# A change to a kernel

A Trainium2 kernel in raw Bass. Each change is traced through the code before it is run; then its result is given, and at the end why.

## The inputs

From the reference program:

~~~python
D_MODEL = 1024
BATCH = 1
SEQ = 256
DEPTH = 1
DEC_BATCH = 1
DEC_SEQ = 1024
PAST_LEN = 256
GRID_W = 64
EPS = 1e-6
D_HY = 512
HY_SHORT = 3
N_BANDS = 8
FILT_EMB = 1 + 2 * N_BANDS
FILT_HID = 64
DECAY_SLOW = -math.log(1e-2) / 1.5
DECAY_FAST = -math.log(1e-2) / 0.3
D_FN = 512
N_FN_GROUPS = 4
FN_GROUP = D_FN // N_FN_GROUPS
D_RG = 1024
N_RG_BLOCKS = 8
RG_BLOCK = D_RG // N_RG_BLOCKS
RG_CONV = 4
RG_C = 8.0
D_FF = -(-8 * D_MODEL // (3 * 256)) * 256
D_IN = 3 * D_HY + D_FN + 2 * D_RG + 3 * D_MODEL
SPLITS = (3 * D_HY, 3 * D_HY + D_FN, 3 * D_HY + D_FN + D_RG, 3 * D_HY + D_FN + 2 * D_RG)
kernel_name = 'hybrid_hyena_fnet_rglru_prefix_step'
_drawn_inputs = setup_inputs
def setup_inputs(seed: int = 0) -> dict:
    key = jax.random.key(seed)
    ks = iter(jax.random.split(key, 48))
    def nrm(shape, scale):
        return jax.random.normal(next(ks), shape, jnp.float32) * scale
    D = D_MODEL
    lam_u = jax.random.uniform(next(ks), (DEPTH, 2, D_RG), jnp.float32, 0.9, 0.999)
    return {
        'x_prompt': nrm((BATCH, SEQ, D), 1.0),
        'x_sample': nrm((DEC_BATCH, DEC_SEQ, D), 1.0),
        'c': nrm((DEC_BATCH, D), 1.0),
        'state_rglru': nrm((DEC_BATCH, DEPTH, 2, D_RG), 0.5),
        'c_ctx': nrm((D,), 1.0),
        'norm1_g': 1.0 + nrm((DEPTH, D), 0.02),
        'norm2_g': 1.0 + nrm((DEPTH, D), 0.02),
        'w_ada': nrm((DEPTH, D, 6 * D), 0.5 * D ** -0.5),
        'b_ada': nrm((DEPTH, 6 * D), 0.01),
        'w_in': nrm((DEPTH, D, D_IN), D ** -0.5),
        'hy_conv_w': nrm((DEPTH, HY_SHORT, 3 * D_HY), HY_SHORT ** -0.5),
        'hy_conv_b': nrm((DEPTH, 3 * D_HY), 0.01),
        'hy_f_w1': nrm((DEPTH, FILT_EMB, FILT_HID), FILT_EMB ** -0.5),
        'hy_f_b1': nrm((DEPTH, FILT_HID), 0.1),
        'hy_f_w2': nrm((DEPTH, FILT_HID, FILT_HID), FILT_HID ** -0.5),
        'hy_f_b2': nrm((DEPTH, FILT_HID), 0.1),
        'hy_f_w3': nrm((DEPTH, FILT_HID, 4 * D_HY), FILT_HID ** -0.5),
        'hy_f_freq': 1.0 + nrm((DEPTH, FILT_HID), 0.1),
        'hy_bias': nrm((DEPTH, 2, D_HY), 0.1),
        'w_a': nrm((DEPTH, D_HY, D), D_HY ** -0.5),
        'w_b': nrm((DEPTH, D_FN, D), D_FN ** -0.5),
        'rg_conv_w': nrm((DEPTH, RG_CONV, D_RG), RG_CONV ** -0.5),
        'rg_conv_b': nrm((DEPTH, D_RG), 0.01),
        'rg_wr': nrm((DEPTH, 2, N_RG_BLOCKS, RG_BLOCK, RG_BLOCK), RG_BLOCK ** -0.5),
        'rg_br': nrm((DEPTH, 2, D_RG), 0.01),
        'rg_wi': nrm((DEPTH, 2, N_RG_BLOCKS, RG_BLOCK, RG_BLOCK), RG_BLOCK ** -0.5),
        'rg_bi': nrm((DEPTH, 2, D_RG), 0.01),
        'rg_lam': jnp.log(lam_u) - jnp.log1p(-lam_u),
        'w_c': nrm((DEPTH, D_RG, D), D_RG ** -0.5),
        'w_o': nrm((DEPTH, D, D), D ** -0.5),
        'w_gu': nrm((DEPTH, D, 2 * D_FF), D ** -0.5),
        'w_down': nrm((DEPTH, D_FF, D), D_FF ** -0.5),
        'final_g': 1.0 + nrm((D,), 0.02),
    }
def setup_inputs(seed=0):
    import zlib
    import numpy as np
    out = dict(_drawn_inputs(seed))
    spreads = {}
    factors = {'state_rglru': 8.0,
     'norm1_g': 3.687,
     'norm2_g': 8.0,
     'rg_br': 29.325,
     'rg_bi': 26.166,
     'final_g': 7.554,
     'rg_conv_b': 6.258}
    for name, (base, spread) in spreads.items():
        noise = np.random.default_rng([zlib.crc32(name.encode()), seed]).standard_normal(out[name].shape)
        drawn = base * np.exp(spread * noise) if base else spread * noise
        out[name] = __import__('jax').numpy.asarray(drawn.astype(out[name].dtype))
    for name, factor in factors.items():
        out[name] = (out[name] * factor).astype(out[name].dtype)
    return out
~~~

## The kernel

This version passes the check below. Parts that the changes do not touch are left out, as marked.

~~~python
import math
from contextlib import ExitStack
import numpy as np
import concourse.bass as bass
from concourse import mybir
F32 = mybir.dt.float32
F32R = mybir.dt.float32r
ALU = mybir.AluOpType
ACT = mybir.ActivationFunctionType
AX_X = mybir.AxisListType.X
P = 128
D = 1024
KD = D // P
LAT, CTX = 1024, 256
T = LAT + CTX
# ... lines 16 to 21 left out
D_FF = 2816
FF = D_FF // P
# ... lines 24 to 50 left out
TILES_A, TILES_C, TILES_O = 4, 8, 8
# ... lines 52 to 54 left out
MIX_TILES = OUT_TILE0 + 2 * TILES_A + TILES_C + TILES_O
# ... lines 56 to 58 left out
UNITS = FF
HALF = 512
KH = KD // 2
DOWN_TILE0 = MIX_TILES + 2 * UNITS
N_TILES = DOWN_TILE0 + FF
DOWN_FIRST, DOWN_STEP = 2, 4
DOWN_GROUPS = [list(range(0, DOWN_FIRST))] + [list(range(d, d + DOWN_STEP)) for d in range(DOWN_FIRST, FF, DOWN_STEP)]
ACT_ROWS = 8
RAW_SLOTS = 3
# ... lines 68 to 151 left out
        for out, terms, first in ((w[i], terms_w, None), (x[i], terms_x, temp(12 + s))):
            sums.append((out, [(a, c) for a, c in terms if abs(c) > 1e-9], first))
    for k in range(4):
        for out, terms, first in sums:
# ... lines 156 to 167 left out
class Chain:
    def __init__(self, eng, sem):
        self.eng, self.sem, self.n = eng, sem, 0
# ... lines 171 to 185 left out
    def restart(self):
        self.settle()
        if self.n:
            self.eng.sem_clear(self.sem)
        self.n = 0
# ... lines 191 to 215 left out
def places(buf, width, first=0):
# ... lines 217 to 230 left out
def inverse_places(buf):
    def at(name, a=None, b=None):
        part = 0 if "re" in name else 1
        if a is not None:
            lo, hi = 2 * (a - 1) + part, 2 * (b - 1) + part
# ... lines 236 to 246 left out
def build_program(nc, dr):
    ctx = ExitStack()
    with ctx:
        def sem(name):
            return ctx.enter_context(nc.semaphore(name))
        def sb(stack, name, shape, dt=F32):
            return stack.enter_context(nc.sbuf_tensor(name, shape, dt))
        w_raw = [sb(ctx, f"w_raw{s}", [P, D]) for s in range(2)]
        w_hi = [sb(ctx, f"w_hi{s}", [P, D], F32R) for s in range(2)]
# ... lines 256 to 262 left out
        h_hi = sb(ctx, "h_hi", [P, KD, T], F32R)
        h_lo = sb(ctx, "h_lo", [P, KD, T], F32R)
# ... lines 265 to 279 left out
        banks = ctx.enter_context(nc.psum_tensor("ps", [P, 8 * 512], F32))
        ps = [banks[:, 512 * b:512 * b + 512] for b in range(8)]
# ... lines 282 to 360 left out
        x1 = sb(low_stack, "x1", [P, KD, T])
# ... lines 362 to 372 left out
        wo_first.append(sb(early, "wo_first1", [P, D], F32R))
# ... lines 374 to 376 left out
        sb(st, "under_sq_end", [P, D])
        u_st = sb(st, "u_st", [P, KD, HALF])
        t_ab = sb(st, "t_ab", [P, 2, HALF])
        sq_o = sb(st, "sq_o", [P, HALF])
        sb(st, "under_sq_first", [P, 136 + D])
        sq_first = sb(st, "sq_first", [P, HALF])
        sq_ctx = sb(st, "sq_ctx", [P, CTX])
        st.close()
# ... lines 385 to 391 stand in the diff
        sb(st, "under_u_hi", [P, D])
        u_hi, u_lo = sb(st, "u_hi", [P, D], F32R), sb(st, "u_lo", [P, D], F32R)
        s34_hi, s34_lo = sb(st, "s34_hi", [P, D], F32R), sb(st, "s34_lo", [P, D], F32R)
        s_raw = sb(st, "s_raw", [P, 2, HALF])
        p1_s = sb(st, "p1_s", [P, HALF])
        sb(st, "under_u2_s", [P, 136 + D])
        u2_s = sb(st, "u2_s", [P, HALF])
        st.close()
        st = ExitStack()
        sq_end = [sb(st, f"sq_end{s}", [P, HALF]) for s in range(2)]
        sb(st, "under_act_raw1", [P, 4 * D])
# ... lines 403 to 410 left out
        last = ExitStack()
# ... lines 412 to 420 left out
        act_v = x1[:, KD - 1, :]
        act_raw = [act_raw0, act_raw1, act_raw2]
# ... lines 423 to 426 left out
        T1 = [(h_hi[:, i, HALF:LAT], h_lo[:, i, HALF:LAT]) for i in range(KH)]
# ... lines 428 to 430 left out
        T4 = [quarter((7, 0)[i // 2], i) for i in range(KH)]
# ... lines 432 to 441 left out
        raw_in = [sem(f"raw_in{s}") for s in range(2)]
# ... lines 443 to 469 left out
        sq_ready = sem("sq_ready")
# ... lines 471 to 496 left out
        sq_summed = sem("sq_summed")
        u2_ready, h2_hi, h2_ready = sem("u2_ready"), sem("h2_hi"), sem("h2_ready")
        shift_diff = sem("shift_diff")
        b_ready, b22_hi, b22_ready = sem("b_ready"), sem("b22_hi"), sem("b22_ready")
        t1_made, t1_hi, t1_ready = sem("t1_made"), sem("t1_hi"), sem("t1_ready")
# ... lines 502 to 508 stand in the diff
        a_done, b_done, c_done, d_done = sem("a_done"), sem("b_done"), sem("c_done"), sem("d_done")
        cg_done, cu_done = sem("cg_done"), sem("cu_done")
        a_snapped, p5_snapped = sem("a_snapped"), sem("p5_snapped")
        c11_made, c12_made, c21_made, c22_made = sem("c11_made"), sem("c12_made"), sem("c21_made"), sem("c22_made")
        g0_silu, g1_silu, cg_silu = sem("g0_silu"), sem("g1_silu"), sem("cg_silu")
        cu_used = sem("cu_used")
        acts_made, acts_stored = sem("acts_made"), sem("acts_stored")
        row_stored, row_back = sem("row_stored"), sem("row_back")
        row_loaded = [sem(f"row_loaded{r}") for r in range(2)]
        act_in = [sem(f"act_in{r}") for r in range(RAW_SLOTS)]
        ahi_ready, act_ready = sem("ahi_ready"), sem("act_ready")
        down_split = sem("down_split")
        f_done = [sem(f"f_done{b}") for b in range(8)]
# ... lines 522 to 539 left out
        LAST = UNITS - 1
        LAST_GROUP = len(DOWN_GROUPS) - 1
        BANK_A, BANK_B, BANK_C, BANK_D, BANK_CG, BANK_CU = 0, 1, 2, 3, 7, 4
# ... lines 543 to 545 left out
        def down_bank(g, p, m):
            v = KD * p + m
            if g < LAST_GROUP:
                return (v + 5) % 8, 3 * g + v // 8
            return v % END_BANKS, 3 * LAST_GROUP + v // END_BANKS
# ... lines 551 to 556 left out
        def act_row(d):
            return KH + d if d < DOWN_FIRST else (d - DOWN_FIRST) % ACT_ROWS
        def split_count(d):
            return 2 * d + 2 if d < DOWN_FIRST else d + 3
# ... lines 561 to 565 left out
        def raw_z(n):
# ... lines 567 to 570 left out
            slot, nth = n % 2, 1 if n < 2 else n // 2
# ... lines 572 to 583 left out
        def _(sp):
# ... lines 585 to 775 left out
            for d, h in enumerate((h_hi, h_lo)):
                raw = h[:, 0:3, 0:HALF].bitcast(F32)
# ... lines 778 to 797 left out
        def _(pool):
# ... lines 799 to 807 left out
            def split(t, slot, hi, lo):
                pool.wait_ge(raw_in[slot % 2], t * 8 + (16 - 8 * (slot % 2)))
# ... lines 810 to 812 left out
                nc.gpsimd.tensor_tensor(lo[:], w_raw[slot % 2][:], hi[:].bitcast(F32),
                                        ALU.subtract).then_inc(split_done, 1)
# ... lines 815 to 820 left out
            def split_gates(n):
# ... lines 822 to 831 left out
                nc.gpsimd.tensor_tensor(r_lo[:], r_mats[:], r_hi[:].bitcast(F32), ALU.subtract).then_inc(r_split, 1)
# ... lines 833 to 840 left out
            for n in range(2, len(chunks)):
                t = OUT_TILE0 + n
                pool.wait_ge(*branch_done(sum(chunks[:n - 1]) - 1, 2))
                split(t, n % 2, w_hi[n % 2], w_lo[n % 2])
# ... lines 845 to 848 left out
            def halves(raw, hi, lo, made, count):
                nc.gpsimd.tensor_tensor(hi[:], raw[:], zero_col[:].to_broadcast([P, D]), ALU.add).then_inc(pool_hi, 1)
                pool.wait_ge(pool_hi, count)
                nc.gpsimd.tensor_tensor(lo[:], raw[:], hi[:].bitcast(F32), ALU.subtract).then_inc(made, 1)
            def remainder(src, hi, lo, made):
# ... lines 854 to 870 stand in the diff
                pool.wait_ge(raw_in[0], 16 * j + (raw0 + 32))
                pool.wait_ge(cg_done, j)
                halves(w_raw[0], w_hi[0], w_lo[0], g_split, 2 * j + 2)
                pool.wait_ge(s12_rounded, j + 1)
                remainder(s_flat, w_hi[1][:], w_lo[1][:], s12_split)
                pool.wait_ge(raw_in[1], 16 * j + (raw0 + 32))
                pool.wait_ge(c_done, j)
                halves(w_raw[1], u_hi, u_lo, u_split, 2 * j + 3)
                pool.wait_ge(s34_rounded, j + 1)
                remainder(s_flat, s34_hi[:], s34_lo[:], s34_split)
            for d in range(FF):
                g = group_of(d)
                if d == 0:
                    pool.wait_ge(cg_done, UNITS)
                elif d == 1:
                    pool.wait_ge(a_done, 3 * LAST + 2)
                elif g == 1:
                    pool.wait_ge(a_done, 3 * UNITS)
                else:
                    b, use = down_bank(g - 2, 2, KD - 1)
                    pool.wait_ge(f_done[b], use + 1)
                pool.wait_ge(raw_in[d % 2], raw0 + 16 * UNITS + 32 + 16 * (d // 2))
                hi, lo = down_slots(g)[d if g == 0 else (d - DOWN_FIRST) % DOWN_STEP]
                halves(w_raw[d % 2], hi, lo, down_split, 2 * UNITS + 2 + d)
        @block.tensor
        def _(pe):
# ... lines 897 to 901 left out
            def projection(use, ws, xs, cols, made=None, pieces=(0, 1, 2)):
                for b in pieces:
                    a, e, _ = PIECES[b]
                    pe.wait_ge(proj_free[b], use)
# ... lines 906 to 920 left out
            def ada_row_unit(units, it, j, slots, loads):
                out, done = mix_unit(units, it, j)
                for n, slot in enumerate(slots):
                    pe.wait_ge(ada_in[slot], loads)
# ... lines 925 to 1082 left out
            def l3_half(c, order, first, last):
                j0 = 14 * order
                t = 6 * c + (L3_TILE0 + 3 * order)
                slot = 3 * order % 2
# ... lines 1087 to 1167 left out
            def norm2_sum(p):
                a, e, _ = PIECES[p]
                b = NORM_BANKS[p]
                if p < 2:
                    pe.wait_ge(other_free[b], 12)
                pe.wait_ge(mix_free[b], out_base[b])
                pe.wait_ge(sq_summed, (KD - 1) * (p + 1))
                mm(mix(b)[:, 0:e - a], ones[:], sq_sum[p], start=True, stop=True).then_inc(mix_done[b], 1)
            for p, (a, e, _) in enumerate(PIECES):
                for i, m in enumerate(OUT_ORDER[p]):
# ... lines 1178 to 1194 left out
                    if p and i == 2 - p:
                        norm2_sum(p - 1)
            def product(bank, w, at, xs, start, done, made=None):
                for i in range(KH):
# ... lines 1199 to 1201 left out
                    ins = split_product(ps[bank][:, 0:HALF], [w[0][:, cols], w[1][:, cols]], xs[i],
                                        start and i == 0, i == KH - 1, not start)
                ins.then_inc(done, 1)
            def context_product(bank, w, done, first):
                for k in range(KD):
                    if first:
                        pe.wait_ge(h2_ready, KD + k + 1)
                    cols = slice(k * P, (k + 1) * P)
                    ins = split_product(ps[bank][:, 0:CTX], [w[0][:, cols], w[1][:, cols]],
# ... lines 1211 to 1216 stand in the diff
                    pe.wait_ge(o_free[BANK_B], 3 * KD // OUT_BANKS)
                    pe.wait_ge(h2_ready, KD)
                else:
# ... lines 1220 to 1226 stand in the diff
                    pe.wait_ge(c22_made, j)
# ... lines 1228 to 1233 stand in the diff
                product(BANK_D, W_S12, 0, T1, True, d_done, t1_ready if first else None)
# ... lines 1235 to 1246 stand in the diff
                    pe.wait_ge(c21_made, j)
                product(BANK_C, W_U, HALF, T4, True, c_done, t4_ready if first else None)
                pe.wait_ge(s34_split, j + 1)
                pe.wait_ge(p5_snapped, j + 1)
# ... lines 1251 to 1256 stand in the diff
            after_up = {BANK_A: (c22_made, UNITS), BANK_B: (c11_made, UNITS), BANK_C: (c21_made, UNITS),
                        BANK_D: (c12_made, UNITS), BANK_CG: (cg_silu, UNITS), BANK_CU: (cu_used, UNITS)}
            def down(g, p, m):
                a, e, _ = PIECES[p]
                b, use = down_bank(g, p, m)
                if use:
                    pe.wait_ge(f_free[b], use)
                elif b in after_up:
                    pe.wait_ge(*after_up[b])
                slots, ds = down_slots(g), DOWN_GROUPS[g]
                for q, d in enumerate(ds):
                    if p == 0 and m == 0:
                        pe.wait_ge(down_split, d + 1)
                        pe.wait_ge(act_ready, split_count(d))
                    ins = split_product(ps[b][:, 0:e - a], [w[:, m * P:(m + 1) * P] for w in slots[q]],
                                        [h_hi[:, act_row(d), a:e], h_lo[:, act_row(d), a:e]], q == 0,
                                        q == len(ds) - 1)
                ins.then_inc(f_done[b], 1)
# ... lines 1275 to 1301 left out
        def _(act):
# ... lines 1303 to 1310 left out
            def take_proj(use, b):
                act.wait_ge(proj_done[b], use + 1)
# ... lines 1313 to 1508 left out
            def round_z(n):
                raw, loaded, count, _ = raw_z(n)
# ... lines 1511 to 1513 left out
            def l3_pass(c, first, last):
                for order in range(2):
# ... lines 1516 to 1532 left out
                    for j in range(3):
                        src, free = take_mix(u3, c, j0 + j)
                        w = min(4, NT - 4 * j)
                        fn(ztok[:, 4 * j:4 * j + w, :].rearrange("p a c -> p (a c)"), src[:, 0:w * P],
                           ACT.Copy).then_inc(free, 1)
                    gate(1, (0, 1, 2) if first and order == 0 else (2,))
                    gate(2, (0,))
                    for j in range(6):
# ... lines 1541 to 1543 left out
                        fn(part[:, at, :], src[:].rearrange("p (a c) -> p a c", a=4), ACT.Copy).then_inc(free, 1)
                    gate(2, (1,))
                    src, free = take_mix(u3, c, j0 + 9)
                    fn(hy_y[:, 16:20, :].rearrange("p a c -> p (a c)"), src[:], ACT.Copy).then_inc(free, 1)
                    by_pair = hy_y[:, :, :].rearrange("p (f b) c -> p f (b c)", b=2)
                    for j, pair in enumerate(PAIRS):
# ... lines 1550 to 1555 left out
                        fn(by_pair[:, at:at + 3:2, :], src[:].rearrange("p (a x) -> p a x", a=2),
                           ACT.Copy).then_inc(free, 1)
# ... lines 1558 to 1560 left out
                    if not (last and order == 1):
# ... lines 1562 to 1571 left out
                    for b in range(3):
                        act.wait_ge(*branch_done(7, b))
                round_z(n)
            for b in range(3):
                act.wait_ge(*branch_done(15, b))
# ... lines 1577 to 1582 stand in the diff
                act.wait_ge(mix_done[b], out_base[b] + 1)
                fn(mix(b)[:, 0:e - a], mix(b)[:, 0:e - a], ACT.Sqrt, bias=eps[:, 0:1],
                   scale=1.0 / D).then_inc(mix_free[b], 1)
            def norm2_round(p, k):
                a, e, seq = PIECES[p]
                act.wait_ge(u2_ready, norm2_count(p, k))
                fn(h_hi[:, k, a:e], norm2_u(p, k), ACT.Identity,
                   bias=mod[:, 3 * KD + k, seq:seq + 1]).then_inc(h2_hi, 1)
# ... lines 1591 to 1593 left out
            def shift(i):
                return mod[:, 3 * KD + KH + i, 0:1]
# ... lines 1596 to 1599 left out
            def round_t1(i):
                act.wait_ge(t1_made, i + 1)
                fn(T1[i][0], u_st[:, i, :], ACT.Copy).then_inc(t1_hi, 1)
# ... lines 1603 to 1610 left out
            def round_t4(i):
                act.wait_ge(t4_made, i + 1)
                wo_free((7, 0)[i // 2])
                fn(T4[i][0], u_st[:, KH + i, :], ACT.Copy).then_inc(t4_hi, 1)
            ROUND_AT = {3: ((round_b22, 0), (round_t1, 0)), 4: ((round_b22, 1), (round_t1, 1)),
                        5: ((round_t2, 0), (round_t3, 0)), 6: ((round_t2, 1), (round_t3, 1))}
            for p, (a, e, _) in enumerate(PIECES):
# ... lines 1618 to 1626 stand in the diff
                        for k in NORM_AT.get(i, ()):
                            if k < KD:
                                norm2_round(0, k)
                    if p == 2:
                        if i == 1:
                            norm2_root(1)
                        if i == 2:
                            act.wait_ge(s12_made, 1)
                            wo_free(2)
                            own(fn(w_hi[1][:, 0:HALF], w_raw[1][:, HALF:D], ACT.Copy))
# ... lines 1637 to 1709 stand in the diff
                act.wait_ge(f_free[b], use + 1)
                if k >= 3:
                    act.wait_ge(sq3_summed, (KD - 1) * p + k - 2)
                elif k and p:
                    act.wait_ge(sq3_summed, (KD - 1) * p)
                dst = sq_end[k % 2][:, 0:e - a] if k else sq_end_sum[p]
                fn(dst, x1[:, k, a:e], ACT.Square).then_inc(sq3_ready, 1)
            def end_root(p):
                a, e, _ = PIECES[p]
                act.wait_ge(ms3_ready, p + 1)
                fn(rstd_end[:, a // 64:e // 64], END_SUM[p], ACT.Sqrt, bias=eps[:, 0:1],
                   scale=1.0 / D).then_inc(root3_ready, 1)
# ... lines 1722 to 1732 left out
            act.wait_ge(down_split, FF)
# ... lines 1734 to 1743 left out
        def _(dve):
# ... lines 1745 to 1753 left out
            def proj_taken(use):
                for b in range(3):
                    dve.wait_ge(proj_free[b], use + 1)
            dve.wait_ge(filt_in, 32)
            ts(f_bias[:, :], f_vec[:, 0:2], f_vec[:, 2:3], None, ALU.mult).then_inc(f_bias_set, 1)
            def sum_square(k):
                dve.wait_ge(sq_ready, k + 1)
# ... lines 1761 to 2057 left out
            def split_z(n):
# ... lines 2059 to 2062 left out
                if 4 <= n < 12:
                    hi, lo = h_hi[:, n - 4, :], h_lo[:, n - 4, :]
                else:
                    hi, lo = z2_hi[:, n % 12, :], z2_lo[:, n % 12, :]
# ... lines 2067 to 2159 left out
            tt(vec[:, DIFF:DIFF + KH], mod[:, 3 * KD + KH:4 * KD, 0], mod[:, 3 * KD:3 * KD + KH, 0],
               ALU.subtract).then_inc(shift_diff, 1)
            def add_square(p, i):
                a, e, _ = PIECES[p]
                dve.wait_ge(sq_ready, KD * (p + 1) + i + 1)
                if p or i > 1:
                    dve.wait_ge(sq_summed, (KD - 1) * p + i - 1)
                tt(sq_sum[p], sq_sum[p], sq_o[:, 0:e - a], ALU.add).then_inc(sq_summed, 1)
            def norm2_root(p):
                a, e, _ = PIECES[p]
                b = NORM_BANKS[p]
                dve.wait_ge(mix_free[b], out_base[b] + 1)
                own(nc.vector.reciprocal(mix(b)[:, 0:e - a], mix(b)[:, 0:e - a]))
            def norm2_part(p, k):
                a, e, seq = PIECES[p]
                if k < KD:
                    if p and k >= 2:
                        dve.wait_ge(h2_ready, norm2_count(p, k - 2))
                    stt(norm2_u(p, k), x1[:, k, a:e], norm_a[:, k, seq:seq + 1],
                        mix(NORM_BANKS[p])[:, 0:e - a], ALU.mult, ALU.mult).then_inc(u2_ready, 1)
                if k:
                    dve.wait_ge(h2_hi, norm2_count(p, k - 1))
                    stt(h_lo[:, k - 1, a:e], norm2_u(p, k - 1), mod[:, 3 * KD + k - 1, seq:seq + 1],
                        h_hi[:, k - 1, a:e].bitcast(F32), ALU.add, ALU.subtract).then_inc(h2_ready, 1)
            def shift(i):
                return mod[:, 3 * KD + KH + i, 0:1]
            def scaled(out, k):
                return stt(out, x1[:, k, HALF:LAT], norm_a[:, k, 0:1], mix(NORM_BANKS[1])[:, 0:HALF],
                           ALU.mult, ALU.mult)
            def make_first(i):
                a, b = t_ab[:, i % 2, :], half_b[i % 2]
                if i >= 2:
                    dve.wait_ge(t3_ready, i - 1)
                own.add(scaled(a, i))
                scaled(b, KH + i).then_inc(b_ready, 1)
                own.settle()
                tt(u_st[:, i, :], a, u_st[:, i, :], ALU.subtract).then_inc(t1_made, 1)
                dve.wait_ge(b_ready, i + 1)
                dve.wait_ge(t1_made, i + 1)
                tt(a, b, a, ALU.subtract).then_inc(t3_made, 1)
            def make_second(i):
# ... lines 2201 to 2208 stand in the diff
                tt(u_st[:, KH + i, :], u_st[:, KH + i, :], b, ALU.subtract).then_inc(t4_made, 1)
            def make_third(i):
                dve.wait_ge(t2_hi, i + 1)
                stt(T2[i][1], half_b[i % 2], shift(i), T2[i][0].bitcast(F32), ALU.add,
                    ALU.subtract).then_inc(t2_ready, 1)
# ... lines 2214 to 2232 stand in the diff
            def make_s34():
# ... lines 2234 to 2240 stand in the diff
                    b = v % OUT_BANKS
                    dve.wait_ge(x_loaded[m], 32)
# ... lines 2243 to 2251 stand in the diff
                            norm2_root(0)
                        for k in NORM_AT.get(i, ()):
                            norm2_part(0, k)
                    if p == 2:
# ... lines 2256 to 2297 stand in the diff
                dve.wait_ge(p5_snapped, j + 1)
                dve.wait_ge(a_snapped, 3 * j + 3)
                tt(act_v[:, HALF:LAT], ps[BANK_A][:, 0:HALF], act_v[:, HALF:LAT], ALU.add).then_inc(c22_made, 1)
                dve.wait_ge(c_done, j + 1)
                tt(act_v[:, 0:HALF], ps[BANK_C][:, 0:HALF], act_v[:, 0:HALF], ALU.add).then_inc(c21_made, 1)
                dve.wait_ge(g1_silu, j + 1)
                dve.wait_ge(c22_made, j + 1)
                tt(act_v[:, HALF:LAT], u2_s[:], act_v[:, HALF:LAT], ALU.mult).then_inc(acts_made, 1)
# ... lines 2306 to 2317 stand in the diff
                    raw = (h_hi, h_lo)[d][:, 0:3, 0:HALF].bitcast(F32)
                    two = [x[:, 0:LAT].rearrange("p (a c) -> p a c", a=2) for x in (lo, hi)]
                    dve.wait_ge(ahi_ready, split_count(d) - 1)
                    tt(two[0], raw[:, 0:2, :], two[1], ALU.subtract).then_inc(act_ready, 1)
                    dve.wait_ge(ahi_ready, split_count(d))
                    tt(lo[:, LAT:T], raw[:, 2, 0:CTX], hi[:, LAT:T], ALU.subtract).then_inc(act_ready, 1)
                else:
                    dve.wait_ge(ahi_ready, split_count(d))
                    tt(lo, act_raw[(d - DOWN_FIRST) % RAW_SLOTS][:], hi, ALU.subtract).then_inc(act_ready, 1)
            def add_down(g, p, m):
                a, e, seq = PIECES[p]
                b, use = down_bank(g, p, m)
                dve.wait_ge(f_done[b], use + 1)
                if g == 0 and p == 0 and m == KD - 1:
                    dve.wait_ge(row_back, 16)
                stt(x1[:, m, a:e], ps[b][:, 0:e - a], mod[:, 5 * KD + m, seq:seq + 1], x1[:, m, a:e],
# ... lines 2334 to 2339 stand in the diff
                    for m in range(KD):
                        add_down(g, p, m)
                        if KD * p + m in nexts:
                            act_remainder(nexts[KD * p + m])
            def add_square_end(p, k):
                dve.wait_ge(sq3_ready, KD * p + k + 1)
# ... lines 2346 to 2489 left out
~~~

## The check

Each version is built for the chip and then run in the instruction-level simulator with its race detector on. The run must end, and the outputs must be finite and agree with the reference within bounds. A version can fail by a data race, a semaphore race, a deadlock, NaN or inf, wrong values, a read of memory that it has not written, or a refusal by the build. The simulator fills memory that was never written with NaN and refuses most reads of bytes that still belong to an earlier tile.

## Change 1, to the kernel above

~~~diff
--- before.py
+++ after.py
@@ -385,7 +385,11 @@
         sq_sum = [sq_first[:, :], t_ab[:, 0, :], sq_ctx[:, :]]
         half_b = [ps[7][:, 0:HALF], ps[4][:, 0:HALF]]
         def norm2_u(p, k):
-            return u_st[:, KH + k % 2, 0:CTX] if p else u_st[:, k, :]
+            return x1[:, KD - 1, (k % 2) * CTX:(k % 2 + 1) * CTX] if p else u_st[:, k, :]
+        def sq_slot(p, i):
+            if p < 2:
+                return sq_o[:, :]
+            return sq_o[:, (i % 2) * CTX:(i % 2 + 1) * CTX]
         def norm2_count(p, k):
             return (KD if p else 0) + k + 1
         st = ExitStack()
@@ -502,7 +506,7 @@
         t2_made, t2_hi, t2_ready = sem("t2_made"), sem("t2_hi"), sem("t2_ready")
         t3_made, t3_hi, t3_ready = sem("t3_made"), sem("t3_hi"), sem("t3_ready")
         t4_made, t4_hi, t4_ready = sem("t4_made"), sem("t4_hi"), sem("t4_ready")
-        s12_made, s34_made = sem("s12_made"), sem("s34_made")
+        s12_made, s34_made, u_rounded = sem("s12_made"), sem("s34_made"), sem("u_rounded")
         s12_rounded, s34_rounded = sem("s12_rounded"), sem("s34_rounded")
         g_split, u_split, s12_split, s34_split = sem("g_split"), sem("u_split"), sem("s12_split"), sem("s34_split")
         pool_hi = sem("pool_hi")
@@ -854,17 +858,50 @@
                 nc.gpsimd.tensor_tensor(lo, src, hi.bitcast(F32), ALU.subtract).then_inc(made, 1)
             s_flat = s_raw[:, :, :].rearrange("p a c -> p (a c)")
             raw0 = 8 * MIX_TILES
+            def add_square_ctx(i):
+                pool.wait_ge(sq_ready, KD * 3 + i + 1)
+                if i > 1:
+                    pool.wait_ge(sq_summed, (KD - 1) * 2 + i - 1)
+                nc.gpsimd.tensor_tensor(sq_sum[2], sq_sum[2], sq_slot(2, i), ALU.add).then_inc(sq_summed, 1)
+            def t1_remainder(i):
+                pool.wait_ge(t1_hi, i + 1)
+                nc.gpsimd.tensor_tensor(T1[i][1], u_st[:, i, :], T1[i][0].bitcast(F32),
+                                        ALU.subtract).then_inc(t1_ready, 1)
+            def t4_remainder(i):
+                pool.wait_ge(t4_hi, i + 1)
+                nc.gpsimd.tensor_tensor(T4[i][1], u_st[:, KH + i, :], T4[i][0].bitcast(F32),
+                                        ALU.subtract).then_inc(t4_ready, 1)
             v = 2 * KD + OUT_ORDER[2].index(1)
             pool.wait_ge(o_done[v % OUT_BANKS], v // OUT_BANKS + 1)
             pool.wait_ge(raw_in[0], raw0 + 16)
             halves(w_raw[0], w_hi[0], w_lo[0], g_split, 1)
+            pool.wait_ge(raw_in[1], raw0 + 16)
+            nc.gpsimd.tensor_tensor(w_raw[1][:, HALF:D], w_raw[1][:, 0:HALF], w_raw[1][:, HALF:D],
+                                    ALU.add).then_inc(pool_hi, 1)
+            pool.wait_ge(pool_hi, 2)
+            pool.wait_ge(g_split, 1)
+            nc.gpsimd.tensor_tensor(w_raw[0][:, 0:HALF], w_raw[1][:, HALF:D], w_raw[0][:, 0:HALF],
+                                    ALU.subtract).then_inc(s12_made, 1)
+            for i in range(1, 4):
+                add_square_ctx(i)
             pool.wait_ge(s12_rounded, 1)
             remainder(w_raw[1][:, HALF:D], w_hi[1][:, 0:HALF], w_lo[1][:, 0:HALF], pool_hi)
-            pool.wait_ge(pool_hi, 2)
+            pool.wait_ge(pool_hi, 3)
             remainder(w_raw[0][:, 0:HALF], w_hi[1][:, HALF:D], w_lo[1][:, HALF:D], s12_split)
-            pool.wait_ge(raw_in[1], raw0 + 32)
-            pool.wait_ge(t2_made, KH)
-            halves(w_raw[1], u_hi, u_lo, u_split, 3)
+            add_square_ctx(4)
+            t1_remainder(0)
+            add_square_ctx(5)
+            t1_remainder(1)
+            add_square_ctx(6)
+            add_square_ctx(7)
+            t4_remainder(0)
+            t4_remainder(1)
+            t1_remainder(2)
+            t1_remainder(3)
+            t4_remainder(2)
+            t4_remainder(3)
+            pool.wait_ge(u_rounded, 1)
+            remainder(w_raw[1][:], u_hi[:], u_lo[:], u_split)
             pool.wait_ge(s34_rounded, 1)
             remainder(s_flat, s34_hi[:], s34_lo[:], s34_split)
             with pool.Fori(1, UNITS) as j:
@@ -1211,6 +1248,14 @@
                                         [h_hi[:, k, LAT:T], h_lo[:, k, LAT:T]], k == 0, k == KD - 1)
                 ins.then_inc(done, 1)
             W_G, W_U, W_S12, W_S34 = (w_hi[0], w_lo[0]), (u_hi, u_lo), (w_hi[1], w_lo[1]), (s34_hi, s34_lo)
+            def context(j, first=False):
+                if not first:
+                    pe.wait_ge(cg_silu, j)
+                context_product(BANK_CG, W_G, cg_done, first)
+                pe.wait_ge(u_split, j + 1)
+                if not first:
+                    pe.wait_ge(cu_used, j)
+                context_product(BANK_CU, W_U, cu_done, False)
             def up_unit(j, first=False):
                 pe.wait_ge(g_split, j + 1)
                 if first:
@@ -1220,7 +1265,6 @@
                     pe.wait_ge(c11_made, j)
                 product(BANK_B, W_G, HALF, B21, True, b_done)
                 if first:
-                    norm2_sum(2)
                     pe.wait_ge(o_free[BANK_A], 3 * KD // OUT_BANKS)
                 else:
                     pe.wait_ge(a_snapped, 3 * j)
@@ -1228,6 +1272,7 @@
                 product(BANK_A, W_G, 0, B11, True, a_done)
                 pe.wait_ge(s12_split, j + 1)
                 if first:
+                    norm2_sum(2)
                     pe.wait_ge(o_free[BANK_D], 3 * KD // OUT_BANKS)
                 else:
                     pe.wait_ge(c12_made, j)
@@ -1235,12 +1280,9 @@
                 pe.wait_ge(a_snapped, 3 * j + 1)
                 product(BANK_A, W_S12, HALF, T2, False, a_done, t2_ready if first else None)
                 if not first:
-                    pe.wait_ge(cg_silu, j)
-                context_product(BANK_CG, W_G, cg_done, first)
-                pe.wait_ge(u_split, j + 1)
-                if not first:
-                    pe.wait_ge(cu_used, j)
-                context_product(BANK_CU, W_U, cu_done, first)
+                    context(j)
+                else:
+                    pe.wait_ge(u_split, j + 1)
                 if first:
                     pe.wait_ge(o_free[BANK_C], 3 * KD // OUT_BANKS)
                 else:
@@ -1251,6 +1293,8 @@
                 product(BANK_D, W_S34, HALF, B22, False, d_done, b22_ready if first else None)
                 pe.wait_ge(a_snapped, 3 * j + 2)
                 product(BANK_A, W_S34, 0, T3, False, a_done, t3_ready if first else None)
+                if first:
+                    context(j, first)
             up_unit(0, first=True)
             with pe.Fori(1, UNITS) as j:
                 up_unit(j)
@@ -1577,6 +1621,7 @@
             for m in range(KD):
                 act.wait_ge(side_used, KD + m + 1)
                 fn(h_hi[:, m, :], x1[:, m, :], ACT.Copy).then_inc(mhi_ready, 1)
+            raw0 = 8 * MIX_TILES
             def norm2_root(p):
                 a, e, _ = PIECES[p]
                 b = NORM_BANKS[p]
@@ -1618,9 +1663,11 @@
                 for i, m in enumerate(OUT_ORDER[p]):
                     v = KD * p + i
                     act.wait_ge(o_free[v % OUT_BANKS], v // OUT_BANKS + 1)
-                    if v > 1 and i:
+                    if p < 2 and v > 1 and i:
                         act.wait_ge(sq_summed, (KD - 1) * p + i - 1)
-                    fn(sq_o[:, 0:e - a] if i else sq_sum[p], x1[:, m, a:e], ACT.Square).then_inc(sq_ready, 1)
+                    elif p == 2 and i:
+                        act.wait_ge(sq_summed, (KD - 1) * p + max(i - 2, 0))
+                    fn(sq_slot(p, i) if i else sq_sum[p], x1[:, m, a:e], ACT.Square).then_inc(sq_ready, 1)
                     if p == 1:
                         if i == min(NORM_AT):
                             norm2_root(0)
@@ -1637,73 +1684,95 @@
                             fn(w_hi[1][:, HALF:D], w_raw[0][:, 0:HALF], ACT.Copy).then_inc(s12_rounded, 1)
                         for made, k in ROUND_AT.get(i, ()):
                             made(k)
+            round_t4(0)
+            round_t4(1)
             for i in range(2, KH):
                 round_b22(i)
                 round_t1(i)
+            act.wait_ge(sq_summed, 3 * (KD - 1))
+            act.wait_ge(a_done, 1)
+            fn(p1_s[:], ps[BANK_A][:, 0:HALF], ACT.Copy).then_inc(a_snapped, 1)
+            norm2_root(2)
             for i in range(2, KH):
                 round_t2(i)
                 round_t3(i)
-            for i in range(KH):
                 round_t4(i)
-            norm2_root(2)
-            for k in range(KD):
-                norm2_round(2, k)
+            act.wait_ge(raw_in[1], raw0 + 32)
+            act.wait_ge(t1_ready, KH)
+            act.wait_ge(t2_made, KH)
+            fn(u_hi[:], w_raw[1][:], ACT.Copy).then_inc(u_rounded, 1)
             s_flat = s_raw[:, :, :].rearrange("p a c -> p (a c)")
-            def up_unit(j, first=False, last=False):
-                act.wait_ge(s34_made, j + 1)
-                if first:
-                    act.wait_ge(h2_ready, 2 * KD)
-                    act.wait_ge(t4_ready, KH)
-                else:
-                    act.wait_ge(a_done, 3 * j)
-                fn(s34_hi[:], s_flat, ACT.Copy).then_inc(s34_rounded, 1)
-                act.wait_ge(a_done, 3 * j + 1)
-                if not first:
-                    act.wait_ge(acts_made, 3 * j)
-                fn(p1_s[:], ps[BANK_A][:, 0:HALF], ACT.Copy).then_inc(a_snapped, 1)
-                act.wait_ge(d_done, 2 * j + 1)
-                if first:
-                    act.wait_ge(row_stored, 16)
-                    act.wait_ge(u2_ready, norm2_count(2, KD - 1))
-                else:
-                    act.wait_ge(acts_stored, 16 * j)
-                fn(act_v[:, HALF:LAT], ps[BANK_D][:, 0:HALF], ACT.Copy).then_inc(p5_snapped, 1)
+            def gate_first(j):
                 act.wait_ge(c11_made, j + 1)
                 fn(p1_s[:], p1_s[:], ACT.Silu).then_inc(g0_silu, 1)
+            def u2_snapshot(j):
                 act.wait_ge(a_done, 3 * j + 2)
                 fn(u2_s[:], ps[BANK_A][:, 0:HALF], ACT.Copy).then_inc(a_snapped, 1)
-                if not last:
-                    act.wait_ge(s12_made, j + 2)
-                    fn(w_hi[1][:], s_flat, ACT.Copy).then_inc(s12_rounded, 1)
+            def round_s12(j):
+                act.wait_ge(s12_made, j + 1)
+                fn(w_hi[1][:], s_flat, ACT.Copy).then_inc(s12_rounded, 1)
+            def gate_context(j):
                 act.wait_ge(cg_done, j + 1)
                 fn(act_v[:, LAT:T], ps[BANK_CG][:, 0:CTX], ACT.Silu).then_inc(cg_silu, 1)
+            def gate_second(j):
                 act.wait_ge(c12_made, j + 1)
                 fn(u2_s[:], u2_s[:], ACT.Silu).then_inc(g1_silu, 1)
                 act.wait_ge(a_done, 3 * j + 3)
                 fn(act_v[:, 0:HALF], ps[BANK_A][:, 0:HALF], ACT.Copy).then_inc(a_snapped, 1)
-            up_unit(0, first=True)
+            def up_unit(j):
+                act.wait_ge(s34_made, j + 1)
+                act.wait_ge(a_done, 3 * j)
+                fn(s34_hi[:], s_flat, ACT.Copy).then_inc(s34_rounded, 1)
+                act.wait_ge(a_done, 3 * j + 1)
+                act.wait_ge(acts_made, 3 * j)
+                fn(p1_s[:], ps[BANK_A][:, 0:HALF], ACT.Copy).then_inc(a_snapped, 1)
+                act.wait_ge(d_done, 2 * j + 1)
+                act.wait_ge(acts_stored, 16 * j)
+                fn(act_v[:, HALF:LAT], ps[BANK_D][:, 0:HALF], ACT.Copy).then_inc(p5_snapped, 1)
+                gate_first(j)
+                u2_snapshot(j)
+            act.wait_ge(t4_ready, KH)
+            act.wait_ge(s34_made, 1)
+            fn(s34_hi[:], s_flat, ACT.Copy).then_inc(s34_rounded, 1)
+            act.wait_ge(d_done, 1)
+            act.wait_ge(row_stored, 16)
+            act.wait_ge(b_ready, KH)
+            fn(act_v[:, HALF:LAT], ps[BANK_D][:, 0:HALF], ACT.Copy).then_inc(p5_snapped, 1)
+            u2_snapshot(0)
+            for k in range(KD):
+                norm2_round(2, k)
+            gate_first(0)
+            round_s12(1)
+            gate_second(0)
+            gate_context(0)
             with act.Fori(1, LAST) as j:
                 up_unit(j)
-            up_unit(LAST, last=True)
-            for d in range(FF):
+                round_s12(j + 1)
+                gate_context(j)
+                gate_second(j)
+            up_unit(LAST)
+            gate_context(LAST)
+            def act_round_first(d):
+                hi = h_hi[:, act_row(d), :]
+                raw = (h_hi, h_lo)[d][:, 0:3, 0:HALF].bitcast(F32)
+                act.wait_ge(cu_done, UNITS)
+                act.wait_ge(row_loaded[d], 48)
+                fn(hi[:, 0:LAT].rearrange("p (a c) -> p a c", a=2), raw[:, 0:2, :], ACT.Copy).then_inc(ahi_ready, 1)
+                fn(hi[:, LAT:T], raw[:, 2, 0:CTX], ACT.Copy).then_inc(ahi_ready, 1)
+            for d in range(DOWN_FIRST):
+                act_round_first(d)
+            gate_second(LAST)
+            for d in range(DOWN_FIRST, FF):
                 g = group_of(d)
-                hi = h_hi[:, act_row(d), :]
-                if g == 0:
-                    act.wait_ge(cu_done, UNITS)
-                    act.wait_ge(row_loaded[d], 48)
-                    raw = (h_hi, h_lo)[d][:, 0:3, 0:HALF].bitcast(F32)
-                    fn(hi[:, 0:LAT].rearrange("p (a c) -> p a c", a=2), raw[:, 0:2, :], ACT.Copy).then_inc(ahi_ready, 1)
-                    fn(hi[:, LAT:T], raw[:, 2, 0:CTX], ACT.Copy).then_inc(ahi_ready, 1)
+                if g == 1:
+                    act.wait_ge(act_ready, split_count(DOWN_FIRST - 1))
+                    act.wait_ge(a_done, 3 * UNITS)
                 else:
-                    if g == 1:
-                        act.wait_ge(act_ready, split_count(DOWN_FIRST - 1))
-                        act.wait_ge(a_done, 3 * UNITS)
-                    elif g > 1:
-                        b, use = down_bank(g - 2, 2, KD - 1)
-                        act.wait_ge(f_done[b], use + 1)
-                    n = d - DOWN_FIRST
-                    act.wait_ge(act_in[n % RAW_SLOTS], 16 * (n // RAW_SLOTS + 1))
-                    fn(hi, act_raw[n % RAW_SLOTS][:], ACT.Copy).then_inc(ahi_ready, 1)
+                    b, use = down_bank(g - 2, 2, KD - 1)
+                    act.wait_ge(f_done[b], use + 1)
+                n = d - DOWN_FIRST
+                act.wait_ge(act_in[n % RAW_SLOTS], 16 * (n // RAW_SLOTS + 1))
+                fn(h_hi[:, act_row(d), :], act_raw[n % RAW_SLOTS][:], ACT.Copy).then_inc(ahi_ready, 1)
             def end_square(p, k):
                 a, e, _ = PIECES[p]
                 b, use = down_bank(LAST_GROUP, p, k)
@@ -2201,8 +2270,6 @@
                 b = half_b[i % 2]
                 dve.wait_ge(b22_hi, i + 1)
                 stt(B22[i][1], b, shift(i), B22[i][0].bitcast(F32), ALU.add, ALU.subtract).then_inc(b22_ready, 1)
-                dve.wait_ge(t1_hi, i + 1)
-                tt(T1[i][1], u_st[:, i, :], T1[i][0].bitcast(F32), ALU.subtract).then_inc(t1_ready, 1)
                 dve.wait_ge(b22_ready, i + 1)
                 tt(b, b, u_st[:, i, :], ALU.subtract).then_inc(t2_made, 1)
                 dve.wait_ge(t2_made, i + 1)
@@ -2214,19 +2281,10 @@
                 dve.wait_ge(t3_hi, i + 1)
                 stt(T3[i][1], t_ab[:, i % 2, :], vec[:, DIFF + i:DIFF + i + 1], T3[i][0].bitcast(F32), ALU.add,
                     ALU.subtract).then_inc(t3_ready, 1)
-            def make_fourth(i):
-                dve.wait_ge(t4_hi, i + 1)
-                tt(T4[i][1], u_st[:, KH + i, :], T4[i][0].bitcast(F32), ALU.subtract).then_inc(t4_ready, 1)
             g_raw = [w_raw[0][:, 0:HALF], w_raw[0][:, HALF:D]]
             u_raw = [w_raw[1][:, 0:HALF], w_raw[1][:, HALF:D]]
             s_a, s_b = s_raw[:, 0, :], s_raw[:, 1, :]
             raw0 = 8 * MIX_TILES
-            def s12_in_place():
-                dve.wait_ge(raw_in[1], raw0 + 16)
-                own(tt(u_raw[1], u_raw[0], u_raw[1], ALU.add))
-                dve.wait_ge(g_split, 1)
-                own(tt(g_raw[0], u_raw[1], g_raw[0], ALU.subtract))
-                dve.sem_inc(s12_made, 1)
             def make_s12():
                 own(tt(s_a, u_raw[0], u_raw[1], ALU.add))
                 return tt(s_b, s_a, g_raw[0], ALU.subtract)
@@ -2234,7 +2292,7 @@
                 own(tt(s_b, g_raw[1], s_b, ALU.subtract))
                 tt(s_a, g_raw[0], u_raw[0], ALU.subtract).then_inc(s34_made, 1)
             T_AT = {2: ((make_first, 0),), 3: ((make_first, 1),), 4: ((make_second, 0),), 5: ((make_second, 1),),
-                    6: ((make_third, 0),), 7: ((make_first, 2), (make_third, 1), (make_first, 3))}
+                    6: ((make_third, 0), (make_first, 2)), 7: ((make_third, 1), (make_first, 3))}
             for p, (a, e, seq) in enumerate(PIECES):
                 for i, m in enumerate(OUT_ORDER[p]):
                     v = KD * p + i
@@ -2243,9 +2301,9 @@
                     dve.wait_ge(o_done[b], v // OUT_BANKS + 1)
                     stt(x1[:, m, a:e], ps[b][:, 0:e - a], mod[:, 2 * KD + m, seq:seq + 1], x1[:, m, a:e],
                         ALU.mult, ALU.add).then_inc(o_free[b], 1)
-                    if i >= 2:
+                    if p < 2 and i >= 2:
                         add_square(p, i - 1)
-                    if i == KD - 1:
+                    if p < 2 and i == KD - 1:
                         add_square(p, i)
                     if p == 1:
                         if i == min(NORM_AT):
@@ -2256,42 +2314,34 @@
                         if i == 1:
                             norm2_root(1)
                             dve.wait_ge(mix_free[4], out_base[4])
-                        if i == 2:
-                            s12_in_place()
                         for made, k in T_AT.get(i, ()):
                             made(k)
             for i in range(2, KH):
                 make_second(i)
             for i in range(2, KH):
                 make_third(i)
-            for i in range(KH):
-                make_fourth(i)
-            norm2_root(2)
-            for k in range(KD + 1):
-                norm2_part(2, k)
+            dve.wait_ge(t3_ready, KH)
             for slot in range(2):
                 dve.wait_ge(raw_in[slot], raw0 + 32)
             own(make_s12())
             make_s34()
-            own.restart()
-            def up_unit(j, first=False, last=False):
-                if not first:
-                    dve.wait_ge(s12_split, j + 1)
-                    make_s34()
+            def finish_first(j):
                 dve.wait_ge(a_snapped, 3 * j + 1)
                 dve.wait_ge(b_done, j + 1)
                 tt(p1_s[:], ps[BANK_B][:, 0:HALF], p1_s[:], ALU.add).then_inc(c11_made, 1)
-                if not last:
-                    dve.wait_ge(s34_split, j + 1)
-                    for slot in range(2):
-                        dve.wait_ge(raw_in[slot], 16 * j + (raw0 + 48))
-                    own(make_s12())
-                    dve.sem_inc(s12_made, 1)
+            def next_s12(j):
+                dve.wait_ge(s34_split, j + 1)
+                for slot in range(2):
+                    dve.wait_ge(raw_in[slot], 16 * j + (raw0 + 48))
+                own(make_s12())
+                dve.sem_inc(s12_made, 1)
+            def finish_context(j, before):
                 dve.wait_ge(cg_silu, j + 1)
                 dve.wait_ge(cu_done, j + 1)
                 tt(act_v[:, LAT:T], act_v[:, LAT:T], ps[BANK_CU][:, 0:CTX], ALU.mult).then_inc(acts_made, 1)
-                dve.wait_ge(acts_made, 3 * j + 1)
+                dve.wait_ge(acts_made, 3 * j + before + 1)
                 dve.sem_inc(cu_used, 1)
+            def finish_second(j):
                 dve.wait_ge(a_snapped, 3 * j + 2)
                 dve.wait_ge(d_done, 2 * j + 2)
                 tt(u2_s[:], ps[BANK_D][:, 0:HALF], u2_s[:], ALU.add).then_inc(c12_made, 1)
@@ -2306,12 +2356,27 @@
                 dve.wait_ge(g0_silu, j + 1)
                 dve.wait_ge(c21_made, j + 1)
                 tt(act_v[:, 0:HALF], p1_s[:], act_v[:, 0:HALF], ALU.mult).then_inc(acts_made, 1)
-            up_unit(0, first=True)
+            dve.wait_ge(row_stored, 16)
+            norm2_root(2)
+            for k in range(KD + 1):
+                norm2_part(2, k)
+            finish_first(0)
+            next_s12(0)
+            finish_second(0)
+            finish_context(0, 2)
             own.restart()
             with dve.Fori(1, LAST) as j:
-                up_unit(j)
+                dve.wait_ge(s12_split, j + 1)
+                make_s34()
+                finish_first(j)
+                next_s12(j)
+                finish_context(j, 0)
+                finish_second(j)
                 own.restart()
-            up_unit(LAST, last=True)
+            dve.wait_ge(s12_split, LAST + 1)
+            make_s34()
+            finish_first(LAST)
+            finish_context(LAST, 0)
             def act_remainder(d):
                 hi, lo = h_hi[:, act_row(d), :].bitcast(F32), h_lo[:, act_row(d), :]
                 if d < DOWN_FIRST:
@@ -2334,6 +2399,7 @@
                     ALU.mult, ALU.add).then_inc(f_free[b], 1)
             for d in range(DOWN_FIRST):
                 act_remainder(d)
+            finish_second(LAST)
             for g in range(LAST_GROUP):
                 nexts = dict(zip((10, 14, 18, 22) if g == 0 else (2, 5, 8, 11), DOWN_GROUPS[g + 1]))
                 for p in range(3):
~~~

### Trace

1. The diff in order.
- `norm2_u(p)` for p=2 moves from `u_st[KH..]` to two 256-column slots of `x1[:, 7, 0:512]`; `sq_slot` halves `sq_o` for p=2.
- New semaphore `u_rounded`.
- Pool takes the context square adds, T1/T4 remainders and in-place S12; ACT now makes `u_hi`.
- PE: `context(j)` runs last in unit 0 and in its old place otherwise; `norm2_sum(2)` moves after the B11 product.
- ACT: context-square waits, round order, unit 0 unrolled, last `gate_second` placed after `act_round_first`.
- DVE: T1/T4 remainders, S12 and p=2 squares removed; `make_first(2)` moves to i=6; unit 0 and the last unit are split up.

2. Does `sq_summed` still count? DVE adds 7+7=14; Pool adds i=1..7, giving 15..21. Pool's add 1 waits `sq_ready` 26, and ACT issues that square after `sq_summed` 14, so Pool cannot increment early. ACT at i=3 waits 14+1=15 (add 1, slot 1 free); at i=4 it waits 16 (slot 0); at i=7 it waits 19. `norm2_sum(2)` waits 7*3=21. Closed.

3. Does `pool_hi` still count? First halves 1, u sum 2, remainder 3. Loop j=1: `halves(..., 2*j+2)` expects 4 and `2*j+3` expects 5. The removed `halves(w_raw[1], ..., 3)` is replaced one for one. The in-place write of `w_raw[0][:, 0:HALF]` waits `g_split` 1, and its input sum waits `pool_hi` 2. All operands are in SBUF, so Pool is legal. Closed.

4. Can the p=2 stretch deadlock? ACT at i=2 squares first, then waits `s12_made` 1. Pool gives it before `add_square_ctx(1)`. ACT then gives `s12_rounded`, and squares 3 and 4 need adds 1 and 2, which Pool issues before waiting on `s12_rounded`. `t1_remainder(0)` needs `t1_hi` 1 (ACT, i=3); `add_square_ctx(5)` needs the i=5 square, which waits 17, add 3. Later `t4_remainder(0)` and `(1)` are fed by `round_t4(0)` and `(1)` just after the loop. No cycle.

5. Overlays, in columns from the stack base: `u_st` 1024..5120, `t_ab` 5120..6144, `sq_o` 6144..6656. Over them lie `u_hi` (u_st 0,1), `u_lo` (2,3), `s34_hi` (4,5), `s34_lo` (6,7), `s_raw` (t_ab) and `p1_s` (sq_o).
- `u_hi` write: waits `t1_ready` KH and `t2_made` KH, so Pool and DVE reads have ended.
- `s34_hi`: waits `t4_ready` KH.
- `s_raw`: DVE waits `t3_ready` KH.
- `p1_s`: ACT waits `sq_summed` 21.
All close on printed lines.

6. `x1[:, 7]` as scratch. DVE waits `row_stored` 16 before writing columns 0:512, while `norm2_part(2, 7)` reads columns 1024:1280, so there is no overlap. ACT writes `act_v[:, HALF:LAT]` after `b_ready` KH, which follows DVE's last read of row 7 in 512:1024. `act_v[:, 0:HALF]` is written after `c12_made` 1, issued on DVE after the k=8 norm part; the Trainium skill gives VectorE a strict FIFO queue with a flush between operations. Closed.

7. `make_first(2)` at i=6: it waits `t3_ready` 1, which `make_third(0)` just gave, and that also ended the reads of `half_b[0]` and `t_ab[:, 0]`. PE writes banks 7 and 4 in unit 0 only inside `context`, whose first product waits `h2_ready` 9 and up, after every DVE use. Closed.

8. Unit 0 semaphores: DVE runs `finish_second(0)` (acts_made 1,2), then `finish_context(0, 2)` waits `acts_made` 3. In unit 1, `before`=0 waits 4. `act_v` snapshots and `a_snapped` 1,2,3 keep their order. PE: A1 done, `a_snapped` 1, A2, C, `p5_snapped` 1, D, `a_snapped` 2, A3, then context. ACT reaches the norm rounds after `u2_snapshot(0)`, so PE progresses. No deadlock.

9. Who frees the weight buffers after unit 0? Pool loop, j=1: `pool.wait_ge(cg_done, j)` then writes `w_hi[0]`, `w_lo[0]`. CG is now the last reader of W_G, so `cg_done` 1 covers it. Next, `pool.wait_ge(c_done, j)` then `halves(w_raw[1], u_hi, u_lo, u_split, 2 * j + 3)`. The readers of W_U are two: `product(BANK_C, W_U, ...)` giving `c_done`, and `context_product(BANK_CU, W_U, cu_done, False)`.
Before the change CU came before C on PE, and matmuls complete in program order, so `c_done` 1 implied CU was finished. In unit 0 the order is now C, D, A, CG, CU. `c_done` 1 fires long before CU reads `u_hi` and `u_lo`.

10. Does another wait order CU(0) before Pool's `u_hi` write? Pool at j=1 passes `raw_in[0]` raw0+48, `cg_done` 1, `s12_rounded` 2, `raw_in[1]` raw0+48 and `c_done` 1. `cg_done` 1 is set by the CG product, which precedes CU. `s12_rounded` 2 comes from ACT's `round_s12(1)`, issued before `gate_context(0)` and needing only `s12_made` 2 from `next_s12(0)`. That precedes `finish_context(0, 2)`, the only place DVE waits `cu_done`. The raw loads belong to the SP queue, whose lines are left out; they refill `w_raw`, which CU does not read, and DVE takes them before its own `cu_done` wait. No printed line reaches `cu_done` 1. Two 1024-column Pool operations and a remainder stand between `cg_done` and the write, so the bytes may well come out right, but that is timing, not order.

11. Steady units: `context(j)` again precedes C, so `c_done` j for j≥2 covers CU. The hole is unit 0 to 1 only.

12. The tail: `act_round_first(0)` writes `h_hi[:, 4, :]` after `cu_done` UNITS and `row_loaded`, and now stands before `gate_second(LAST)`, which held the `a_done` 3*UNITS wait. PE's C, D and A products of the last unit come after CU. Are any of T4, B22, T3 in `h_hi` rows 4 and 5? Their placement, and what SP waits for before `row_loaded`, are left out. This stays a second possible unordered write, undecided.

13. Weighing: counts, overlays and cycles close. The first fault met is Pool's unit-1 write of `u_hi`/`u_lo` against PE's unit-0 CU read, unordered by every printed wait. The forecast is a data race reported by the detector; the tail rewrite is a weaker second candidate of the same kind.

Verdict before the run: it fails with a data race (chance of passing: 14 in 100).

### Result

The version failed with a data race.

~~~text
RaceCondition: Single-core race (core 0)
WRITE(u_hi) without proper synchronization with prior op READ(u_hi) which is PE instruction #7574, but this WRITE is only synchronized with PE instructions through #7572.
Prior Instruction I-6405 :  PE Matmult out=[dt.float32@ps_set+2048:[[4096, 128], [1, 256]]] in=[dt.float32r@h_lo_set+1024:[[10240, 128], [1, 256]], dt.float32r@u_hi_set:[[1024, 128], [1, 128]]] start_tensor_calc=False stop_tensor_calc=False tile_size=(128, 128) tile_position=(0, 0) 
Current Instruction I-1288 :  PL TensorTensor wait:S[c_done]>=R[Pool_Pool___fori_1264_i_snap_1267] out=[dt.float32r@u_hi_set:[[1024, 128], [1, 1024]]] in=[dt.float32@w_raw1_set:[[1024, 128], [1, 1024]], dt.float32@zero_col_set:[[1, 128], [0, 1024]]] op=AluOpType.add  update:S[pool_hi]++1
~~~

## Trying a fix

Steps 9 and 10 found this fault. The write is Pool's `halves(w_raw[1], u_hi, u_lo, ...)` after `c_done`; the read is PE #7574, `u_hi` against `h_lo` into bank 4, `BANK_CU`, and the write is synchronized with PE only through #7572. Step 12's tail candidate may be the same slip and, if so, also needs a wait.

~~~diff
--- before.py
+++ after.py
@@ -913,4 +913,5 @@
                 pool.wait_ge(raw_in[1], 16 * j + (raw0 + 32))
                 pool.wait_ge(c_done, j)
+                pool.wait_ge(cu_done, j)
                 halves(w_raw[1], u_hi, u_lo, u_split, 2 * j + 3)
                 pool.wait_ge(s34_rounded, j + 1)
@@ -1757,4 +1758,5 @@
                 raw = (h_hi, h_lo)[d][:, 0:3, 0:HALF].bitcast(F32)
                 act.wait_ge(cu_done, UNITS)
+                act.wait_ge(d_done, 2 * UNITS)
                 act.wait_ge(row_loaded[d], 48)
                 fn(hi[:, 0:LAT].rearrange("p (a c) -> p a c", a=2), raw[:, 0:2, :], ACT.Copy).then_inc(ahi_ready, 1)
~~~

`cu_done` j covers the CU reads of unit j-1, and `c_done` still covers C. PE's CU(0) needs only the earlier `u_split` and the norm rounds, so no cycle forms. In the tail, `d_done` 2 * UNITS covers the B22 reads; ACT gave `p5_snapped` UNITS before it. The main risk is another tail race with T3 or with SP's left-out waits. Chance of passing: 80 in 100.

The patched version passed the check.

The run confirms that `pool.wait_ge(cu_done, j)` cures the reported race; on a chip the patched version was not run. "also needs a wait" is unproven: `d_done` rests on B22's left-out placement, was not tested alone, may over-order, and rules out any overlap of `act_round_first` with the last D product. "needs only the earlier `u_split` and the norm rounds" is false: PE first waits for `s34_split` 1, `p5_snapped` 1 and `a_snapped` 2.

## Why change 1 failed

The Trainium skill's TensorE page says matmuls complete in program order. Before the change CU came before C on PE, so `c_done` implied that CU had finished; that order alone protected `u_hi` and `u_lo`.

The skill's architecture page calls unsynchronised access to one memory a real hazard, since engines run independently. A chip lacks the order too; whether bytes are actually spoiled depends on timing (not run).

The trace in hindsight. Steps 9 and 10 decided it, and they hold.

Step 7's claim that banks 7 and 4 are written "only inside `context`" rested on the left-out `NORM_BANKS`, since `norm2_sum(2)` also writes a bank in unit 0. Step 10 left the SP queue's waits open; the message shows that nothing there ordered the pair.

Step 12's doubt about `act_round_first` rested on left-out placements. The patched version adds a wait there, so its pass does not show whether those lines raced without it.

To carry over. When a product is moved later on PE, look at every wait on another engine that frees its operands. If that wait names a product which used to follow it and now precedes it, that wait alone no longer covers the read, and another ordering must.
